# A change to a kernel

A Trainium2 kernel in Tile for eight cores. Each change is traced through the code before it is run; then its result is given, and at the end why.

## The inputs

From the reference program:

~~~python
D_MODEL = 2048
BATCH = 1
SEQ = 256
DEPTH = 1
GDN_HEADS = 8
GDN_DK = 128
GDN_DV = 128
GDN_CONV = 4
GDN_CHUNK = 64
FOX_HEADS = 8
FOX_DH = 128
FOX_BLOCK = 128
MEM_LEN = 256
MEM_HEADS = 4
MEM_DH = 256
D_FF = 4 * D_MODEL
N_BRANCH = 3
EPS = 1e-6
GDN_QK = GDN_HEADS * GDN_DK
GDN_V = GDN_HEADS * GDN_DV
GDN_QKV = 2 * GDN_QK + GDN_V
FOX_W = FOX_HEADS * FOX_DH
MEM_W = MEM_HEADS * MEM_DH
IN_SPLITS = (GDN_QKV, GDN_V, GDN_HEADS, GDN_HEADS, FOX_W, FOX_W, FOX_W, FOX_HEADS, MEM_W, N_BRANCH * D_MODEL)
D_IN = 2 * GDN_QK + 2 * GDN_V + 2 * GDN_HEADS + 3 * FOX_W + FOX_HEADS + MEM_W + N_BRANCH * D_MODEL
kernel_name = "hybrid_gdn_fox_memory_block"
_drawn_inputs = setup_float32
def setup_float32(seed: int = 0) -> dict:
    key = jax.random.key(0)
    ks = jax.random.split(key, 24)
    L, D = DEPTH, D_MODEL
    nrm = lambda k, shape, fan_in: jax.random.normal(k, shape, jnp.float32) * (fan_in ** -0.5)
    gain = lambda k, shape: 1.0 + 0.02 * jax.random.normal(k, shape, jnp.float32)
    a_log = jnp.log(jax.random.uniform(ks[5], (L, GDN_HEADS), jnp.float32, 1.0, 16.0))
    dt = jnp.exp(jax.random.uniform(ks[6], (L, GDN_HEADS), jnp.float32, np.log(1e-3), np.log(1e-1)))
    dt_bias = dt + jnp.log(-jnp.expm1(-dt))
    return {
        "x": jax.random.normal(ks[0], (BATCH, SEQ, D), jnp.float32),
        "mem": jax.random.normal(ks[1], (BATCH, MEM_LEN, D), jnp.float32),
        "g_mix": gain(ks[2], (L, D)),
        "w_in": nrm(ks[3], (L, D, D_IN), D),
        "conv_w": nrm(ks[4], (L, GDN_CONV, GDN_QKV), GDN_CONV),
        "a_log": a_log,
        "dt_bias": dt_bias,
        "gdn_norm_g": gain(ks[7], (L, GDN_DV)),
        "fox_b_f": jax.random.uniform(ks[8], (L, FOX_HEADS), jnp.float32, 1.0, 4.0),
        "fox_q_norm": gain(ks[9], (L, FOX_DH)),
        "fox_k_norm": gain(ks[10], (L, FOX_DH)),
        "g_mem": gain(ks[11], (L, D)),
        "w_mem_kv": nrm(ks[12], (L, D, 2 * MEM_W), D),
        "mem_q_norm": gain(ks[13], (L, MEM_DH)),
        "mem_k_norm": gain(ks[14], (L, MEM_DH)),
        "w_up_gdn": nrm(ks[15], (L, GDN_V, D), GDN_V),
        "w_up_fox": nrm(ks[16], (L, FOX_W, D), FOX_W),
        "w_up_mem": nrm(ks[17], (L, MEM_W, D), MEM_W),
        "w_out": nrm(ks[18], (L, D, D), D),
        "g_mlp": gain(ks[19], (L, D)),
        "w_ff1": nrm(ks[20], (L, D, D_FF), D),
        "w_ff2": nrm(ks[21], (L, D_FF, D), D_FF),
    }
def setup_float32(seed=0):
    import zlib
    import numpy as np
    out = dict(_drawn_inputs(seed))
    spreads = {}
    factors = {'g_mix': 4.197,
     'gdn_norm_g': 8.0,
     'fox_q_norm': 8.0,
     'fox_k_norm': 8.0,
     'g_mem': 8.0,
     'mem_q_norm': 8.0,
     'mem_k_norm': 8.0,
     'g_mlp': 3.354}
    for name, (base, spread) in spreads.items():
        noise = np.random.default_rng([zlib.crc32(name.encode()), seed]).standard_normal(out[name].shape)
        drawn = base * np.exp(spread * noise) if base else spread * noise
        out[name] = __import__('jax').numpy.asarray(drawn.astype(out[name].dtype))
    for name, factor in factors.items():
        out[name] = (out[name] * factor).astype(out[name].dtype)
    return out
def setup_inputs():
    return {k: jnp.asarray(v).astype(jnp.bfloat16) for k, v in setup_float32(0).items()}
~~~

## The kernel

This version passes the check below. Parts that the changes do not touch are left out, as marked.

~~~python
import numpy as np
import ml_dtypes
import concourse.bass as bass
from concourse import mybir
from concourse.replica_groups import get_hbm_peer
AF = mybir.ActivationFunctionType
ALU = mybir.AluOpType
AX = mybir.AxisListType
BF = mybir.dt.bfloat16
F32 = mybir.dt.float32
ALL = ("core_a", "core_b", "hbm")
EPS = 1e-6
# ... lines 13 to 34 left out
        J, I = i[:, None], i[None, :]
        b[:, 3 + l] = (I // (2 * w) == J // (2 * w)) & ((I // w) % 2 == 1) & ((J // w) % 2 == 0)
    return f, b.astype(ml_dtypes.bfloat16)
def kernel(tc, ins, outs):
    nc = tc.nc
    V, S, G, T, D = nc.vector, nc.scalar, nc.gpsimd, nc.tensor, nc.sync
# ... lines 41 to 43 left out
    btab_d = nc.inline_tensor(btab_np, name="btab")
# ... lines 45 to 47 left out
    with tc.sbuf_pool(name="sb", bufs=1) as sb, tc.psum_pool(name="pb", bufs=3) as pb, \
            tc.psum_pool(name="pg", bufs=3) as pg, tc.psum_pool(name="po", bufs=2) as po:
        def st(shape, dt, name, **kw):
            return sb.tile(shape, dt, name=name, **kw)
        def big(name):
            return pb.tile([128, 512], F32, name=name, tag="big")
        def chain(name, shape=None, dt=F32):
            return pg.tile(shape or [128, 512], dt, name=name, tag="chain")
# ... lines 56 to 62 stand in the diff
            if len(loads) >= window:
                tc.add_manual_dep(i, loads[-window].name, dep_sync, reason="load window")
            loads.append(i)
        pid = D.partition_id()
        par = pid % 2
        mine, theirs = par * 1024, 1024 - par * 1024
        hp = (pid // 2) * 256
        pidT = T.partition_id()
        own = (pidT % 2) * 128
        oth = 128 - own
        def rows_of(src, r0, n, c0, w):
            return src[bass.ds(r0, n), bass.ds(c0, w)].rearrange("(a p) f -> p a f", p=128)
        win, wkv = ins["w_in"][0], ins["w_mem_kv"][0]
        btab = st([128, 10, 128], BF, "btab")
        ftab = st([128, 4, 128], F32, "ftab")
# ... lines 78 to 104 stand in the diff
        S.dma_start(out=rowb[13:14, :], in_=ins["fox_q_norm"][:, :])
        S.dma_start(out=rowb[14:15, :], in_=ins["fox_k_norm"][:, :])
        S.dma_start(out=rowb[15:17, :], in_=ins["mem_q_norm"][0].rearrange("(a f) -> a f", f=128))
        S.dma_start(out=rowb[17:19, :], in_=ins["mem_k_norm"][0].rearrange("(a f) -> a f", f=128))
        S.dma_start(out=rowb[19:21, :], in_=ins["g_mlp"][0].rearrange("(a f) -> a f", f=128))
        hb = st([128, 3], BF, "hb")
        for j, k in enumerate(("a_log", "dt_bias", "fox_b_f")):
            S.dma_start(out=hb[:, j:j + 1], in_=ins[k][:, :].to_broadcast([128, 1]))
        ld(ftab[:], ftab_d[:, :, :])
        ld(btab[:, 1:, :], btab_d[:, 1:, :])
        mt = st([128, 2, 1024], BF, "mt", tag="mt")
        ld(mt[:], ins["mem"][0][:, bass.ds(mine, 1024)].rearrange("(t p) f -> p t f", p=128))
        Wm = st([128, 8, 3, 256], BF, "Wm", tag="wm")
        ld(Wm[:, :, 1, :], rows_of(wkv, mine, 1024, hp, 256))
        ld(Wm[:, :, 0, :], rows_of(win, mine, 1024, hp + 7192, 256))
        ld(Wm[:, :, 2, :], rows_of(wkv, mine, 1024, hp + 1024, 256))
        Wz = st([128, 8, 4, 256], BF, "Wz", tag="wz")
        for j, c0 in enumerate((3072, 6160, 4112, 5136)):
# ... lines 123 to 130 stand in the diff
            for i, r0 in enumerate((mine, theirs)):
                ld(Wg[b][:, 8 * i:8 * i + 8, :], rows_of(win, r0, 1024, pid * 256 + (8216 + 2048 * b), 256))
        def load_ff1(j, tag):
            t = st([128, 8, 1024], BF, f"W1{j}", tag=tag)
            for i in range(4):
                r0 = 1024 * j + 256 * i
                ld(t[:, 2 * i:2 * i + 2, :], ins["w_ff1"][0, r0:r0 + 256, :].rearrange("(a p) f -> p a f", p=128))
# ... lines 138 to 147 stand in the diff
            return tc.collective(replica_groups=[list(range(8))], shared_outs=[t[:] for t in bufs], sems=n)
        def gather(cc, sems, dst, src, a2a=False):
            sem = sems.pop(0)
            pat = dict(rearrange="R p S f -> S p R f") if a2a else dict(repeat="R p f -> S p R f")
            inc = cc.remote_dma_broadcast_einops(dst, src, remote_sem=sem, **pat)
            cc.wait_inc(sem, inc, acquire=[dst])
        def swap(cc, sems, pairs):
            use = [sems.pop(0) for _ in pairs]
            for arm in tc.SwitchCoreId([mybir.EngineType.Pool], n=128):
                p = get_hbm_peer(arm.pa)
                for sem, (dst, src) in zip(use, pairs):
# ... lines 159 to 166 stand in the diff
            onesf = st([128, 128], F32, "onesf")
            V.memset(onesf[:], 1.0)
# ... lines 169 to 171 left out
            def powr(dst, src, scale, eps, e=-0.5):
                n = src.shape[-1]
                G.tensor_scalar(dst, src, scale, eps, op0=ALU.mult, op1=ALU.add)
# ... lines 175 to 180 stand in the diff
                T.transpose(ps[:], src[:], btab[:n, 0, :n])
                V.tensor_copy(dst, ps[:])
            def transposed(src, dst, g0, name):
                for i in range(2):
                    ps = chain(f"tp{name}{i}", [128, 4, 256], BF)
                    for kb in range(4):
                        for tt in range(2):
                            c = (4 * i + kb) * 128
# ... lines 189 to 202 stand in the diff
                             start=kb == 0, stop=kb == 7)
# ... lines 204 to 242 stand in the diff
            for tt in range(2):
                T.matmul(rbp[:, tt * 128:tt * 128 + 128], lhsT=rst[:, tt:tt + 1].to_broadcast([128, 128]),
# ... lines 245 to 278 stand in the diff
            V.tensor_reduce(s6[:].rearrange("p t c -> p (t c)"), s24[:].rearrange("p t c h -> p (t c) h"), axis=AX.X, op=ALU.add)
            sv = st([128, 2, 3], F32, "sv")
            V.tensor_tensor(sv[:], s6[:], rx.unsqueeze(2).to_broadcast([128, 2, 3]), op=ALU.mult)
            beta = st([128, 2], F32, "beta")
            sp = st([128, 2, 2], F32, "sp")
            V.tensor_scalar(sp[:, :, 0], sv[:, :, 1], hbf[:, 1:2], None, op0=ALU.add)
            V.tensor_scalar(sp[:, :, 1], sv[:, :, 2], hbf[:, 2:3], -1.0, op0=ALU.add, op1=ALU.mult)
# ... lines 286 to 288 left out
            S.activation(ea[:], hbf[:, 0:1], AF.Exp)
            S.activation(ab[:], ab[:], AF.Exp, scale=-1.0)
            S.activation(ab[:], ab[:], AF.Ln, bias=1.0)
            V.scalar_tensor_tensor(sp[:], sp[:], 0.0, ab[:], op0=ALU.max, op1=ALU.add)
            gd = st([128, 2], F32, "gd")
            V.tensor_scalar(gd[:], sp[:, :, 0], ea[:], -1.0, op0=ALU.mult, op1=ALU.mult)
            spf = sp[:, :, 1]
# ... lines 296 to 309 stand in the diff
                return ps
            for w, act in ((1, MT), (0, XT)):
                ps = chain(f"mqk{w}")
                for tt in range(2):
                    proj_n(act, lambda kb: Wm[:, kb, w, :], 256, tt, ps[:, tt * 256:tt * 256 + 256])
                d = mS[:, 512 * w:512 * w + 512]
                S.copy(d[:, 0:256], ps[:, 0:256])
                V.tensor_copy(d[:, 256:512], ps[:, 256:512])
# ... lines 318 to 349 stand in the diff
                             start=True, stop=True)
            nq = st([128, 4], F32, "nq")
            V.tensor_scalar(nq[:], nqk[:], 4 * EPS, None, op0=ALU.add)
            r2b = st([128, 2], F32, "r2b")
            V.reciprocal(r2b[:], nq[:, 0:2])
            V.tensor_tensor(r2b[:], r2b[:], beta[:], op=ALU.mult)
# ... lines 356 to 358 left out
            kq = chain("kq", [128, 3, 128])
# ... lines 360 to 366 left out
            swap(cc, sems, [(zvR[:], zvS[:]), (fR[:], fS[:])])
# ... lines 368 to 380 left out
            for l in range(1, 7):
                for tt in range(2):
# ... lines 383 to 390 left out
                    n = st([128, 2, 128], BF, f"TN{l}{tt}", tag=f"TN{tt}", bufs=2)
                    lo = 0 if l < 6 else 1
                    V.tensor_tensor(n[:, lo:, :], t[:, lo:, :], ps[:, lo:2, :], op=ALU.subtract)
                    TA[tt] = n
            BT = st([128, 128], BF, "BT")
# ... lines 396 to 402 stand in the diff
            vtp = small("vtp", [128, 2, 128], BF)
            for tt in range(2):
                T.transpose(vtp[:, tt, :], v2[:, tt * 128:tt * 128 + 128], ident)
# ... lines 406 to 408 left out
            fp = small("fp", [128, 3, 128])
            T.matmul(fp[:, 0, :], lhsT=spf[:, 0:1].to_broadcast([128, 128]), rhs=Up, start=True, stop=True)
# ... lines 411 to 419 left out
            for tt in range(2):
# ... lines 421 to 425 left out
                for j in range(2):
                    S.activation(junk[:, :128], f[:, 128 * j:128 * j + 128], AF.Square, scale=rx[:, tt:tt + 1],
                                 accum_out=fst[:, tt, j:j + 1])
                v = st([128, 128], BF, f"Vf{tt}")
                S.activation(v[:], ps[:, 128:256], AF.Copy, scale=rx[:, tt:tt + 1])
                Vf.append(v)
                t = st([128, 128], F32, f"zt{tt}")
                S.activation(t[:], ps[:, 0:128], AF.Tanh, scale=hr[:, tt, :])
# ... lines 434 to 440 stand in the diff
            V.tensor_tensor(fr[:], fr[:], rx.unsqueeze(2).to_broadcast([128, 2, 2]), op=ALU.mult)
            ftp = small("ftp", [128, 2, 256], BF)
            for tt in range(2):
                fn = st([128, 2, 128], BF, f"fn{tt}")
# ... lines 445 to 458 stand in the diff
                p = st([128, n], BF, "p" + name)
                V.tensor_scalar(p[:], e[:], sm[:], None, op0=ALU.mult)
                return p
            ptp = small("ptp", [128, 3, 128], BF)
            for tt in range(2):
                n = 128 * (tt + 1)
                lp = small(f"lp{tt}", [128, 256])
                T.matmul(lp[:, :n], lhsT=fqT[:, tt * 128:tt * 128 + 128], rhs=fkT[:, :n], start=True, stop=True)
                lg = st([128, n], F32, f"lg{tt}")
                V.tensor_tensor(lg[:], lp[:, :n], fb[:, tt:2 * tt + 1, :].rearrange("p a f -> p (a f)"), op=ALU.add)
# ... lines 469 to 472 left out
            V.tensor_copy(fPT[:], ptp[:])
            fo = small("fo", [128, 256])
# ... lines 475 to 499 stand in the diff
                Vm.append(v)
            mr = st([128, 4], F32, "mr")
            powr(mr[:], mst[:], 1.0 / 256, EPS)
            V.tensor_tensor(mr[:], mr[:], rst[:], op=ALU.mult)
            mT = []
# ... lines 505 to 511 stand in the diff
                t = st([128, 2, 256], BF, f"mT{w}")
                if w == 0:
                    for h in range(2):
                        V.tensor_scalar(t[:, h, :], tp[:, h, :], gmm[:, h:h + 1], None, op0=ALU.mult)
                else:
                    S.copy(t[:], tp[:])
                mT.append(t)
            mpp = small("mpp", [128, 2, 256], BF)
# ... lines 520 to 533 left out
            gather(cc, sems, OT[2][:], omT[:])
# ... lines 535 to 540 left out
            def delta_out(tt):
# ... lines 542 to 544 left out
                else:
                    T.matmul(oa[:], lhsT=PT[:, 2, :], rhs=Z[:, 0, :], start=True, stop=False)
                    T.matmul(oa[:], lhsT=PT[:, 1, :], rhs=Z[:, 1, :], start=False, stop=True)
                c = slice(tt, tt + 1)
                S.activation(junk[:, :128], oa[:], AF.Square, accum_out=ost[:, c])
                V.scalar_tensor_tensor(ost[:, c], ost[:, c], 1.0 / 128, eq[:, c], op0=ALU.mult, op1=ALU.add)
                G.tensor_tensor(orr[:, c], ost[:, c], cst[:, 0:1], op=ALU.pow)
                og = st([128, 128], BF, f"og{tt}")
                V.scalar_tensor_tensor(og[:], oa[:], orr[:, c], zs[tt][:], op0=ALU.mult, op1=ALU.mult)
# ... lines 554 to 560 stand in the diff
            R1 = st([128, 128], BF, "R1")
            V.tensor_tensor(R1[:], Vr[:, 1, :], bz[:], op=ALU.subtract)
            z1 = chain("z1", [128, 128])
            T.matmul(z1[:], lhsT=TA[1][:, 1, :], rhs=R1[:], start=True, stop=True)
# ... lines 565 to 571 stand in the diff
                    ps = big(f"g{b}{cb}")
                    for kb in range(16):
                        T.matmul(ps[:, :256], lhsT=Wg[b][:, kb, cb * 128:cb * 128 + 128], rhs=XT[:, kb, :], start=kb == 0, stop=kb == 15)
                    p = st([128, 256], F32, f"gp{b}{cb}", tag=("ctk", "ctq")[cb])
                    V.tensor_tensor(p[:], ps[:, :256], rbc[:], op=ALU.mult)
                    t = st([128, 256], BF, f"gt{b}{cb}")
                    S.activation(t[:], p[:], AF.Tanh, scale=0.5)
                    gt[b, cb] = t
            xraw = st([128, 2, 256], BF, "xraw")
            ps = small("xrp", [128, 2, 256], BF)
            for kb in range(2):
# ... lines 583 to 611 stand in the diff
                        for r in range(8):
                            T.matmul(ps[:, cb * 128:cb * 128 + 128], lhsT=Wu[b][:, r, cb * 128:cb * 128 + 128],
                                     rhs=OT[b][:, r, hs] if b else OA[h][:, r, :], start=r == 0, stop=r == 7)
                    for cb in range(2):
                        V.scalar_tensor_tensor((acc if b == 1 else tmp)[:, cb, :], gt[b, cb][:, hs], 1.0,
                                               ps[:, cb * 128:cb * 128 + 128], op0=ALU.add, op1=ALU.mult)
# ... lines 618 to 624 stand in the diff
                for cb in range(2):
                    for kb in range(16):
                        T.matmul(ps[:, cb * 128:cb * 128 + 128], lhsT=Wo[:, kb, cb * 128:cb * 128 + 128],
# ... lines 628 to 638 stand in the diff
            sqs = st([128, 2], F32, "sqs")
            V.tensor_copy(sqs[:], sqp[:])
# ... lines 641 to 647 stand in the diff
            rr2 = st([128, 2], F32, "rr2")
            V.tensor_reduce(rr2[:], SQr[:].rearrange("p r f -> p f r"), axis=AX.X, op=ALU.add)
            V.tensor_scalar(rr2[:], rr2[:], 1.0 / 2048, EPS, op0=ALU.mult, op1=ALU.add)
            V.reciprocal(rr2[:], rr2[:])
            x2n = st([128, 2, 256], F32, "x2n", tag="fR")
            for h in range(2):
                xp = small(f"x2p{h}", [128, 256])
# ... lines 655 to 658 left out
            for h in range(2):
                for hbk in range(8):
                    if hbk % 4 == 0:
                        ps = big(f"f1{h}{hbk}")
                    o = (hbk % 4) * 128
                    for kb in range(16):
# ... lines 665 to 687 stand in the diff
                        gather(cc, sems, FO0[:], fin[:].rearrange("p c f -> p (c f)"))
                        D.dma_start(out=out[0, 0:128, :], in_=FO0[:].rearrange("p s f -> p (s f)"))
                    if h == 1 and c:
                        lo = 0 if c == 1 else c
                        F = FO1[c - 1]
                        gather(cc, sems, F[:], fin[:, lo:c + 1, :].rearrange("p c f -> p (c f)"))
                        D.dma_start(out=orows[:, :, lo * 64:c * 64 + 64], in_=F[:])
~~~

## The check

Each version is built for the chip and then run in the instruction-level simulator with its race detector on. The run must end, and the outputs must be finite and agree with the reference within bounds. A version can fail by a data race, a semaphore race, a deadlock, NaN or inf, wrong values, a read of memory that it has not written, or a refusal by the build. The simulator fills memory that was never written with NaN and refuses most reads of bytes that still belong to an earlier tile. Tile gives a tile its slot at its first write; tiles of one tag take their slots in the order in which the code first writes them, while other ready work may be reordered; a deadlock over slots is found when the kernel is built.

## Change 1, to the kernel above

~~~diff
--- before.py
+++ after.py
@@ -56,7 +56,7 @@
         def small(name, shape=None, dt=F32):
             return po.tile(shape or [128, 512], dt, name=name, tag="small")
         loads = []
-        def ld(out_, in_, window=3):
+        def ld(out_, in_, window=2):
             i = D.dma_start(out=out_, in_=in_).ins
             if loads:
                 tc.add_manual_dep(i, loads[-1].name, dep_order, reason="load order")
@@ -78,27 +78,26 @@
         ident = btab[:, 0, :]
         rows = [st([8, 128], BF, f"rows{i}") for i in range(3)]
         rowb = st([21, 128], BF, "rowb")
-        xt = st([128, 2, 2, 1024], BF, "xt", tag="xt")
+        xt = [st([128, 2, 1024], BF, f"xt{i}", tag=f"xt{i}") for i in range(2)]
         Wqkv = st([128, 8, 3, 256], BF, "Wqkv", tag="wa")
         w24 = st([128, 8, 24], BF, "w24")
         S.dma_start(out=btab[:, 0:1, :], in_=btab_d[:, 0:1, :])
         gm3 = ins["g_mix"][0]
         D.dma_start(out=rows[0][:], in_=gm3[bass.ds(mine, 1024)].rearrange("(a f) -> a f", f=128))
         for tt in range(2):
-            ld(xt[:, 0, tt, :], ins["x"][0, tt * 128:tt * 128 + 128, bass.ds(mine, 1024)])
-        ld(Wqkv[:, :, 0, :], rows_of(win, mine, 1024, hp + 1024, 256))
+            ld(xt[0][:, tt, :], ins["x"][0, tt * 128:tt * 128 + 128, bass.ds(mine, 1024)])
         for o, c0, n in ((0, 4096, 16), (16, 7184, 8)):
             D.dma_start(out=w24[:, :, o:o + n],
                         in_=win[bass.ds(mine, 1024), c0:c0 + n].rearrange("(a p) f -> p a f", p=128))
+        D.dma_start(out=rowb[0:12, :].rearrange("(k s) f -> k s f", s=3),
+                    in_=ins["conv_w"][0].rearrange("k (s f) -> k s f", s=3)[:, :, bass.ds(pid * 128, 128)])
+        ld(Wqkv[:, :, 0, :], rows_of(win, mine, 1024, hp + 1024, 256))
+        D.dma_start(out=rows[2][:], in_=ins["g_mem"][0][bass.ds(mine, 1024)].rearrange("(a f) -> a f", f=128))
+        ld(Wqkv[:, :, 1, :], rows_of(win, mine, 1024, hp, 256))
+        ld(Wqkv[:, :, 2, :], rows_of(win, mine, 1024, hp + 2048, 256))
         D.dma_start(out=rows[1][:], in_=gm3[bass.ds(theirs, 1024)].rearrange("(a f) -> a f", f=128))
         for tt in range(2):
-            ld(xt[:, 1, tt, :], ins["x"][0, tt * 128:tt * 128 + 128, bass.ds(theirs, 1024)])
-        D.dma_start(out=rows[2][:], in_=ins["g_mem"][0][bass.ds(mine, 1024)].rearrange("(a f) -> a f", f=128))
-        ld(Wqkv[:, :, 1, :], rows_of(win, mine, 1024, hp, 256))
-        for s in range(3):
-            D.dma_start(out=rowb[4 * s:4 * s + 4, :],
-                        in_=ins["conv_w"][0, :, bass.ds(pid * 128 + s * 1024, 128)])
-        ld(Wqkv[:, :, 2, :], rows_of(win, mine, 1024, hp + 2048, 256))
+            ld(xt[1][:, tt, :], ins["x"][0, tt * 128:tt * 128 + 128, bass.ds(theirs, 1024)])
         hot = st([128, 8], F32, "hot")
         D.dma_start(out=hot[:], in_=eye_d[bass.ds(pid, 1), :].to_broadcast([128, 8]))
         S.dma_start(out=rowb[12:13, :], in_=ins["gdn_norm_g"][:, :])
@@ -123,8 +122,6 @@
             ld(Wz[:, :, j, :], rows_of(win, mine, 1024, hp + c0, 256))
         xs = st([128, 2, 256], BF, "xs")
         D.dma_start(out=xs[:], in_=ins["x"][0][:, bass.ds(pid * 256, 256)].rearrange("(t p) f -> p t f", p=128))
-        gz = st([128, 128], BF, "gz")
-        S.dma_start(out=gz[:], in_=ins["gdn_norm_g"][:, :].to_broadcast([128, 128]))
         Wg = [None] * 3
         for b in (1, 2, 0):
             Wg[b] = st([128, 16, 256], BF, f"Wg{b}", tag=f"f{b}")
@@ -138,10 +135,13 @@
             return t
         OT = [None] + [st([128, 8, 256], BF, f"OT{b}", tag=f"ot{b}") for b in (1, 2)]
         OA = [st([128, 8, 128], BF, f"OA{h}", tag=f"oa{h}") for h in range(2)]
-        scR = st([128, 2, 24], F32, "scR")
+        scR = st([128, 50], F32, "scR")
         kR = st([128, 256], BF, "kR")
         qvR = st([128, 2, 256], BF, "qvR")
-        mR = st([128, 1282], F32, "mR", tag="mR")
+        mR = st([128, 1024], F32, "mR", tag="mR")
+        mvR = st([128, 258], F32, "mvR")
+        YT = st([128, 2, 8, 256], BF, "YT")
+        X2 = st([128, 2, 8, 256], BF, "X2")
         zvR = st([128, 2, 256], BF, "zvR")
         fR = st([128, 2, 256], F32, "fR", tag="fR")
         def collective(bufs, n):
@@ -159,8 +159,8 @@
                     cc.remote_dma(dst, src, remote_sem=sem, pid=p.peer_pid, routing_id=p.peer_routing_id,
                                   dma_engine_mask=p.peer_dma_mask)
             for sem, (dst, _) in zip(use, pairs):
-                cc.wait_inc(sem, bin(p.peer_dma_mask).count("1"), acquire=[dst])
-        with collective([OT[1], OT[2], *OA, scR, kR, qvR, mR, zvR, fR], 10) as cc:
+                cc.wait_inc(sem, bin(p.peer_dma_mask).count("1"), acquire=[dst], expected_ns=2000)
+        with collective([OT[1], OT[2], *OA, scR, kR, qvR, mR, mvR, zvR, fR, YT, X2], 15) as cc:
             sems = list(cc.sems)
             ones = st([128, 128], BF, "ones")
             V.memset(ones[:], 1.0)
@@ -175,6 +175,11 @@
                 o = 0 if e < 0 else 4
                 G.tensor_tensor(dst, dst, cst[:, o:o + n], op=ALU.pow)
             gx = st([128, 24], F32, "gx")
+            warm = st([128, 512], BF, "warm", tag="ctv")
+            V.memset(warm[:], 0.0)
+            wp = small("wp")
+            for _ in range(9):
+                T.matmul(wp[:], lhsT=warm[:, 0:128], rhs=warm[:], start=True, stop=True)
             def gcols(src, dst, name):
                 n = src.shape[0]
                 ps = small("gp" + name, [128, n], BF)
@@ -189,14 +194,20 @@
                             T.transpose(ps[:, kb, tt * 128:tt * 128 + 128], src[:, tt, c:c + 128], ident)
                     d = dst[:, 4 * i:4 * i + 4, :]
                     g = gx[:, g0 + 4 * i:g0 + 4 * i + 4]
-                    if i == 0:
-                        V.tensor_tensor(d, ps[:], g.unsqueeze(2).to_broadcast([128, 4, 256]), op=ALU.mult)
-                    else:
-                        for kb in range(4):
+                    for kb in range(4):
+                        if kb % 2 == 0:
+                            V.tensor_scalar(d[:, kb, :], ps[:, kb, :], g[:, kb:kb + 1], None, op0=ALU.mult)
+                        else:
                             S.activation(d[:, kb, :], ps[:, kb, :], AF.Copy, scale=g[:, kb:kb + 1])
             XT = st([128, 16, 256], BF, "XT", tag="xT")
             gcols(rows[0], gx[:, 0:8], "a")
-            transposed(xt[:, 0], XT[:, 0:8, :], 0, "x0")
+            transposed(xt[0], XT[:, 0:8, :], 0, "x0")
+            scS = st([128, 50], F32, "scS")
+            junk = st([128, 1024], BF, "junk")
+            jund = st([128, 1024], BF, "jund", tag="mt")
+            S.activation(junk[:], xt[0][:, 0, :], AF.Square, accum_out=scS[:, 48:49])
+            V.scalar_tensor_tensor(jund[:], xt[0][:, 1, :], 1.0, xt[0][:, 1, :], op0=ALU.mult, op1=ALU.mult,
+                                   accum_out=scS[:, 49:50])
             def proj_t(j, off, ps):
                 for kb in range(8):
                     T.matmul(ps[:, :256], lhsT=Wqkv[:, kb, j, bass.ds(off, 128)], rhs=XT[:, kb, :],
@@ -204,39 +215,35 @@
                 return ps
             def add_t(ps, rec):
                 T.matmul(ps, lhsT=ident, rhs=rec, start=False, stop=True, skip_group_check=True)
-            kS = st([128, 256], BF, "kS")
-            S.copy(kS[:], proj_t(0, oth, chain("kP"))[:, :256])
             sc = small("sc", [128, 2, 24])
             for tt in range(2):
                 for kb in range(8):
                     T.matmul(sc[:, tt, :], lhsT=XT[:, kb, tt * 128:tt * 128 + 128], rhs=w24[:, kb, :],
                              start=kb == 0, stop=kb == 7)
-            scS = st([128, 2, 24], F32, "scS")
-            V.tensor_copy(scS[:], sc[:])
+            V.tensor_copy(scS[:, 0:48], sc[:].rearrange("p t c -> p (t c)"))
+            swap(cc, sems, [(scR[:], scS[:])])
+            kS = st([128, 256], BF, "kS", tag="kS")
+            S.copy(kS[:], proj_t(0, oth, chain("kP"))[:, :256])
             kps = proj_t(0, own, big("kps"))
-            swap(cc, sems, [(kR[:], kS[:]), (scR[:], scS[:])])
+            swap(cc, sems, [(kR[:], kS[:])])
             qvS = st([128, 2, 256], BF, "qvS")
             S.copy(qvS[:, 0, :], proj_t(1, oth, chain("qP"))[:, :256])
             V.tensor_copy(qvS[:, 1, :], proj_t(2, oth, chain("vP"))[:, :256])
             qps = proj_t(1, own, big("qps"))
             vps = proj_t(2, own, big("vps"))
-            ssq = st([128, 2, 2], F32, "ssq")
-            junk = st([128, 1024], BF, "junk")
-            for i in range(2):
-                for tt in range(2):
-                    S.activation(junk[:], xt[:, i, tt, :], AF.Square, accum_out=ssq[:, tt, i:i + 1])
             swap(cc, sems, [(qvR[:], qvS[:])])
-            gcols(rows[1], gx[:, 8:16], "b")
-            gcols(rows[2], gx[:, 16:24], "m")
             gc = st([128, 21], F32, "gc")
             gcols(rowb, gc[:], "r")
+            dw = st([128, 12, 128], BF, "dw")
+            G.tensor_tensor(dw[:], btab[:, 0:1, :].to_broadcast([128, 12, 128]),
+                            gc[:, 0:12].unsqueeze(2).to_broadcast([128, 12, 128]), op=ALU.mult)
             gqk = st([128, 1], F32, "gqk")
             V.tensor_scalar(gqk[:], gc[:, 13:14], gc[:, 14:15], 128.0 ** -0.5, op0=ALU.mult, op1=ALU.mult)
             gmm = st([128, 2], F32, "gmm")
             V.tensor_tensor(gmm[:], gc[:, 15:17], gc[:, 17:19], op=ALU.mult)
             V.tensor_scalar(gmm[:], gmm[:], 256.0 ** -0.5, None, op0=ALU.mult)
             rst = st([128, 4], F32, "rst")
-            V.tensor_tensor(rst[:, 0:2], ssq[:, :, 0], ssq[:, :, 1], op=ALU.add)
+            V.tensor_tensor(rst[:, 0:2], scS[:, 48:50], scR[:, 48:50], op=ALU.add)
             powr(rst[:, 0:2], rst[:, 0:2], 1.0 / 2048, EPS)
             rx, rm = rst[:, 0:2], rst[:, 2:4]
             rbp = small("rbp", [128, 256])
@@ -245,34 +252,26 @@
                          rhs=ftab[:, 0, :], start=True, stop=True)
             rbc = st([128, 256], F32, "rbc")
             V.tensor_copy(rbc[:], rbp[:])
-            def conv_silu(ps, row, name):
-                cp = st([128, 259], F32, "cp" + name, tag="cp" + name)
-                V.memset(cp[:, 0:3], 0.0)
+            def conv_silu(ps, j, name):
+                cp = st([128, 260], BF, "cp" + name)
+                G.memset(cp[:, 0:3], 0.0)
                 V.tensor_tensor(cp[:, 3:259], ps[:, :256], rbc[:], op=ALU.mult)
-                c = st([128, 256], F32, "cv" + name, tag="cv" + name)
-                if name == "v":
-                    G.tensor_scalar(c[:], cp[:, 0:256], gc[:, row:row + 1], None, op0=ALU.mult)
-                    for i in range(1, 4):
-                        m = st([128, 256], F32, f"cm{i}", tag="cm")
-                        G.tensor_scalar(m[:], cp[:, i:i + 256], gc[:, row + i:row + i + 1], None, op0=ALU.mult)
-                        G.tensor_tensor(c[:], c[:], m[:], op=ALU.add)
-                else:
-                    V.tensor_scalar(c[:], cp[:, 0:256], gc[:, row:row + 1], None, op0=ALU.mult)
-                    for i in range(1, 4):
-                        V.scalar_tensor_tensor(c[:], cp[:, i:i + 256], gc[:, row + i:row + i + 1], c[:], op0=ALU.mult, op1=ALU.add)
+                c = chain("cv" + name)
+                for i in range(4):
+                    T.matmul(c[:, :256], lhsT=dw[:, 3 * i + j, :], rhs=cp[:, i:i + 256], start=i == 0, stop=i == 3)
                 t = st([128, 256], F32, "ct" + name, tag="ct" + name)
-                S.activation(t[:], c[:], AF.Tanh, scale=0.5)
-                o = st([128, 256], BF, "cs" + name)
-                V.scalar_tensor_tensor(o[:], t[:], 1.0, c[:], op0=ALU.add, op1=ALU.mult)
+                S.activation(t[:], c[:, :256], AF.Tanh, scale=0.5)
+                o = st([128, 256], BF, "cs" + name, tag="cs" + name)
+                V.scalar_tensor_tensor(o[:], t[:], 1.0, c[:, :256], op0=ALU.add, op1=ALU.mult)
                 return o
             add_t(kps[:, :256], kR[:])
-            k2 = conv_silu(kps, 4, "k")
+            k2 = conv_silu(kps, 1, "k")
             hbf = st([128, 3], F32, "hbf")
             V.tensor_copy(hbf[:], hb[:])
             hr = st([128, 2, 1], F32, "hr")
             V.tensor_scalar(hr[:, :, 0], rx, 0.5, None, op0=ALU.mult)
             s24 = st([128, 2, 3, 8], F32, "s24")
-            V.tensor_tensor(s24[:].rearrange("p t c h -> p t (c h)"), scS[:], scR[:], op=ALU.add)
+            V.tensor_tensor(s24[:].rearrange("p t c h -> p (t c h)"), scS[:, 0:48], scR[:, 0:48], op=ALU.add)
             V.tensor_tensor(s24[:].rearrange("p t c h -> p (t c) h"), s24[:].rearrange("p t c h -> p (t c) h"),
                             hot[:].unsqueeze(1).to_broadcast([128, 6, 8]), op=ALU.mult)
             s6 = st([128, 2, 3], F32, "s6")
@@ -296,14 +295,30 @@
             S.activation(beta[:], sv[:, :, 0], AF.Tanh, scale=0.5)
             V.tensor_scalar(beta[:], beta[:], 0.5, 0.5, op0=ALU.mult, op1=ALU.add)
             Up = ftab[:, 1, :]
-            gm = st([128, 2, 128], F32, "gm")
+            gm = st([128, 2, 128], F32, "gm", tag="gm")
             for tt in range(2):
                 V.tensor_scalar(gm[:, tt, :], ftab[:, 2, :], gd[:, tt:tt + 1], None, op0=ALU.mult)
+            dp = small("dp", [128, 3, 128])
+            T.matmul(dp[:, 0, :], lhsT=gm[:, 0, :], rhs=Up, start=True, stop=True)
+            T.matmul(dp[:, 1, :], lhsT=gm[:, 1, :], rhs=Up, start=True, stop=True)
+            T.matmul(dp[:, 2, :], lhsT=gm[:, 0, :], rhs=onesf[:], start=True, stop=False)
+            T.matmul(dp[:, 2, :], lhsT=gd[:, 1:2].to_broadcast([128, 128]), rhs=Up, start=False, stop=True)
+            dte = st([128, 3, 128], F32, "dte")
+            S.activation(dte[:], dp[:], AF.Exp)
+            dts = st([128, 2, 128], F32, "dts")
+            V.tensor_tensor(dts[:], dte[:, 0:2, :], btab[:, 1:2, :].to_broadcast([128, 2, 128]), op=ALU.mult)
+            V.tensor_tensor(dte[:, 0:2, :], dte[:, 0:2, :], btab[:, 2:3, :].to_broadcast([128, 2, 128]), op=ALU.mult)
+            add_t(qps[:, :256], qvR[:, 0, :])
+            q2 = conv_silu(qps, 0, "q")
+            add_t(vps[:, :256], qvR[:, 1, :])
+            v2 = conv_silu(vps, 2, "v")
             MT = st([128, 8, 256], BF, "MT", tag="MT")
+            gcols(rows[2], gx[:, 16:24], "m")
             transposed(mt, MT[:], 16, "m")
-            mS = st([128, 1282], F32, "mS", tag="mS")
-            for tt in range(2):
-                S.activation(junk[:], mt[:, tt, :], AF.Square, accum_out=mS[:, 1280 + tt:1281 + tt])
+            mS = st([128, 1024], F32, "mS", tag="xt0")
+            mvS = st([128, 258], F32, "mvS")
+            for tt in range(2):
+                S.activation(junk[:], mt[:, tt, :], AF.Square, accum_out=mvS[:, 256 + tt:257 + tt])
             def proj_n(act, rhs, n, tt, ps):
                 for kb in range(8):
                     T.matmul(ps[:, :n], lhsT=act[:, kb, tt * 128:tt * 128 + 128], rhs=rhs(kb), start=kb == 0, stop=kb == 7)
@@ -318,32 +333,22 @@
             ps = chain("mvP")
             for tt in range(2):
                 proj_n(MT, lambda kb: Wm[:, kb, 2, bass.ds(oth, 128)], 128, tt, ps[:, tt * 128:tt * 128 + 128])
-            S.copy(mS[:, 1024:1280], ps[:, 0:256])
-            add_t(qps[:, :256], qvR[:, 0, :])
-            add_t(vps[:, :256], qvR[:, 1, :])
-            dp = small("dp", [128, 3, 128])
-            T.matmul(dp[:, 0, :], lhsT=gm[:, 0, :], rhs=Up, start=True, stop=True)
-            T.matmul(dp[:, 1, :], lhsT=gm[:, 1, :], rhs=Up, start=True, stop=True)
-            T.matmul(dp[:, 2, :], lhsT=gm[:, 0, :], rhs=onesf[:], start=True, stop=False)
-            T.matmul(dp[:, 2, :], lhsT=gd[:, 1:2].to_broadcast([128, 128]), rhs=Up, start=False, stop=True)
-            dte = st([128, 3, 128], F32, "dte")
-            S.activation(dte[:], dp[:], AF.Exp)
-            q2 = conv_silu(qps, 0, "q")
-            swap(cc, sems, [(mR[:], mS[:])])
-            v2 = conv_silu(vps, 8, "v")
-            dts = st([128, 2, 128], F32, "dts")
-            dti = st([128, 2, 128], F32, "dti")
-            V.tensor_tensor(dts[:], dte[:, 0:2, :], btab[:, 1:2, :].to_broadcast([128, 2, 128]), op=ALU.mult)
-            V.tensor_tensor(dti[:], dte[:, 0:2, :], btab[:, 2:3, :].to_broadcast([128, 2, 128]), op=ALU.mult)
+            S.copy(mvS[:, 0:256], ps[:, 0:256])
+            ps = small("mvO")
+            for tt in range(2):
+                proj_n(MT, lambda kb: Wm[:, kb, 2, bass.ds(own, 128)], 128, tt, ps[:, tt * 128:tt * 128 + 128])
+            mvo = st([128, 256], F32, "mvo")
+            V.tensor_copy(mvo[:], ps[:, 0:256])
+            swap(cc, sems, [(mR[:], mS[:]), (mvR[:], mvS[:])])
             zvS = st([128, 2, 256], BF, "zvS")
-            fS = st([128, 2, 256], F32, "fS", tag="fS")
+            fS = st([128, 2, 256], F32, "fS", tag="mt")
             for tt in range(2):
                 ps = proj_n(XT, lambda kb: Wz[:, kb, :, bass.ds(oth, 128)], 512, tt, big(f"zP{tt}"))
                 V.tensor_copy(zvS[:, tt, :], ps[:, 0:256])
                 S.copy(fS[:, tt, :], ps[:, 256:512])
             nqk = small("nqk", [128, 4])
             for idx, a in ((0, k2), (2, q2)):
-                sq = st([128, 256], BF, f"sq{idx}")
+                sq = st([128, 256], BF, f"sq{idx}", tag=f"sq{idx}")
                 S.activation(sq[:], a[:], AF.Square)
                 for tt in range(2):
                     T.matmul(nqk[:, idx + tt:idx + tt + 1], lhsT=sq[:, tt * 128:tt * 128 + 128], rhs=ones[:, 0:1],
@@ -396,7 +401,7 @@
             PT = st([128, 3, 128], BF, "PT")
             V.scalar_tensor_tensor(BT[:], kk[:, 2, :], r2b[:, 0:1], dte[:, 2, :], op0=ALU.mult, op1=ALU.mult)
             for tt in range(2):
-                V.scalar_tensor_tensor(PT[:, tt, :], kq[:, tt, :], r2b[:, tt:tt + 1], dti[:, tt, :], op0=ALU.mult, op1=ALU.mult)
+                V.scalar_tensor_tensor(PT[:, tt, :], kq[:, tt, :], r2b[:, tt:tt + 1], dte[:, tt, :], op0=ALU.mult, op1=ALU.mult)
             V.scalar_tensor_tensor(PT[:, 2, :], kq[:, 2, :], r2b[:, 0:1], dte[:, 2, :], op0=ALU.mult, op1=ALU.mult)
             rinv = st([128, 2], F32, "rinv")
             powr(rinv[:], nq[:, 0:2], 0.25, 0.0, e=0.5)
@@ -434,7 +439,6 @@
                 z = st([128, 128], F32, f"zz{tt}")
                 V.tensor_scalar(z[:], ps[:, 0:128], hr[:, tt, :], None, op0=ALU.mult)
                 V.scalar_tensor_tensor(z[:], t[:], 1.0, z[:], op0=ALU.add, op1=ALU.mult)
-                G.tensor_tensor(z[:], z[:], gz[:], op=ALU.mult)
                 zs.append(z)
             fr = st([128, 2, 2], F32, "fr")
             powr(fr[:].rearrange("p a b -> p (a b)"), fst[:].rearrange("p a b -> p (a b)"), 1.0 / 128, EPS)
@@ -445,14 +449,14 @@
                 for j in range(2):
                     V.tensor_scalar(fn[:, j, :], fraw[tt][:, 128 * j:128 * j + 128], fr[:, tt, j:j + 1], None, op0=ALU.mult)
                     T.transpose(ftp[:, j, tt * 128:tt * 128 + 128], fn[:, j, :], ident)
-            fqT = st([128, 256], BF, "fqT")
-            fkT = st([128, 256], BF, "fkT")
+            fqT = st([128, 256], BF, "fqT", tag="fqT")
+            fkT = st([128, 256], BF, "fkT", tag="fkT")
             V.tensor_scalar(fqT[:], ftp[:, 0, :], gqk[:], None, op0=ALU.mult)
             S.copy(fkT[:], ftp[:, 1, :])
             def softmax(lg, n, name):
                 mx = st([128, 1], F32, "mx" + name)
                 V.tensor_reduce(mx[:], lg, axis=AX.X, op=ALU.max, negate=True)
-                e = st([128, n], F32, "e" + name)
+                e = st([128, n], F32, "e" + name, tag="ef1" if name[0] == "f" else "e" + name)
                 sm = st([128, 1], F32, "sm" + name)
                 S.activation(e[:], lg, AF.Exp, bias=mx[:], accum_out=sm[:])
                 V.reciprocal(sm[:], sm[:])
@@ -475,25 +479,22 @@
             T.matmul(fo[:, 0:128], lhsT=Vf[0][:], rhs=fPT[:, 0, :], start=True, stop=True)
             T.matmul(fo[:, 128:256], lhsT=Vf[0][:], rhs=fPT[:, 1, :], start=True, stop=False)
             T.matmul(fo[:, 128:256], lhsT=Vf[1][:], rhs=fPT[:, 2, :], start=False, stop=True)
-            obT = st([128, 256], BF, "obT")
+            obT = st([128, 256], BF, "obT", tag="obT")
             S.copy(obT[:], fo[:])
             gather(cc, sems, OT[1][:], obT[:])
-            V.tensor_tensor(rm, mS[:, 1280:1282], mR[:, 1280:1282], op=ALU.add)
+            V.tensor_tensor(rm, mvS[:, 256:258], mvR[:, 256:258], op=ALU.add)
             powr(rm, rm, 1.0 / 2048, EPS)
             mst = st([128, 4], F32, "mst")
             mraw = mS[:, 0:1024].rearrange("p (a f) -> p a f", a=4)
             for w in (1, 0):
                 d = slice(512 * w, 512 * w + 512)
-                G.tensor_tensor(mraw[:, 2 * w:2 * w + 2, :].rearrange("p a f -> p (a f)"), mS[:, d], mR[:, d], op=ALU.add)
+                V.tensor_tensor(mraw[:, 2 * w:2 * w + 2, :].rearrange("p a f -> p (a f)"), mS[:, d], mR[:, d], op=ALU.add)
                 for tt in range(2):
                     S.activation(junk[:, :256], mraw[:, 2 * w + tt, :], AF.Square, scale=rst[:, 2 * w + tt:2 * w + tt + 1],
                                  accum_out=mst[:, 2 * w + tt:2 * w + tt + 1])
             Vm = []
-            ps = small("mvO")
-            for tt in range(2):
-                proj_n(MT, lambda kb: Wm[:, kb, 2, bass.ds(own, 128)], 128, tt, ps[:, tt * 128:tt * 128 + 128])
-            va = st([128, 256], F32, "va")
-            V.tensor_tensor(va[:], ps[:, 0:256], mR[:, 1024:1280], op=ALU.add)
+            va = st([128, 256], F32, "va", tag="gm")
+            V.tensor_tensor(va[:], mvo[:], mvR[:, 0:256], op=ALU.add)
             for tt in range(2):
                 v = st([128, 128], BF, f"Vm{tt}")
                 S.activation(v[:], va[:, tt * 128:tt * 128 + 128], AF.Copy, scale=rm[:, tt:tt + 1])
@@ -505,7 +506,7 @@
             for w in range(2):
                 tp = small(f"mtp{w}", [128, 2, 256], BF)
                 for tt in range(2):
-                    n = st([128, 256], BF, f"mn{w}{tt}")
+                    n = st([128, 256], BF, f"mn{w}{tt}", tag="mn", bufs=2)
                     V.tensor_scalar(n[:], mraw[:, 2 * w + tt, :], mr[:, 2 * w + tt:2 * w + tt + 1], None, op0=ALU.mult)
                     for h in range(2):
                         T.transpose(tp[:, h, tt * 128:tt * 128 + 128], n[:, h * 128:h * 128 + 128], ident)
@@ -554,7 +555,7 @@
                 otp = chain(f"otp{tt}", [128, 128], BF)
                 T.transpose(otp[:], og[:], ident)
                 oaT = st([128, 128], BF, f"oaT{tt}")
-                V.tensor_copy(oaT[:], otp[:])
+                V.tensor_scalar(oaT[:], otp[:], gc[:, 12:13], None, op0=ALU.mult)
                 gather(cc, sems, OA[tt][:], oaT[:])
             bz = chain("bz", [128, 128])
             T.matmul(bz[:], lhsT=BT[:], rhs=Z[:, 0, :], start=True, stop=True)
@@ -565,7 +566,8 @@
             V.tensor_copy(Z[:, 1, :], z1[:])
             delta_out(0)
             delta_out(1)
-            transposed(xt[:, 1], XT[:, 8:16, :], 8, "x1")
+            gcols(rows[1], gx[:, 8:16], "b")
+            transposed(xt[1], XT[:, 8:16, :], 8, "x1")
             gt = {}
             for b in (1, 2, 0):
                 for cb in range(2):
@@ -583,29 +585,25 @@
                 for tt in range(2):
                     T.transpose(ps[:, kb, tt * 128:tt * 128 + 128], xs[:, tt, kb * 128:kb * 128 + 128], ident)
             S.copy(xraw[:], ps[:])
-        Wut = st([128, 24, 256], BF, "Wut", tag="wm")
-        Wu = [Wut[:, 8 * b:8 * b + 8, :] for b in range(3)]
-        for b, k in ((1, "w_up_fox"), (2, "w_up_mem"), (0, "w_up_gdn")):
-            ld(Wu[b], ins[k][0].rearrange("(a p) f -> p a f", p=128))
-        Wo = st([128, 16, 256], BF, "Wo", tag="wo")
-        for i in range(2):
-            ld(Wo[:, 8 * i:8 * i + 8, :], ins["w_out"][0, 1024 * i:1024 * i + 1024, :].rearrange("(a p) f -> p a f", p=128))
-        W1 = [load_ff1(0, "wa"), load_ff1(1, "wz")]
-        W2 = []
-        for j in range(4):
-            t = st([128, 2, 2048], BF, f"W2{j}", tag=("f1", "f2", "f0", "wm")[j])
+            Wut = st([128, 24, 256], BF, "Wut", tag="wm")
+            Wu = [Wut[:, 8 * b:8 * b + 8, :] for b in range(3)]
+            for b, k in ((1, "w_up_fox"), (2, "w_up_mem"), (0, "w_up_gdn")):
+                ld(Wu[b], ins[k][0].rearrange("(a p) f -> p a f", p=128))
+            Wo = st([128, 16, 256], BF, "Wo", tag="wo")
             for i in range(2):
-                ld(t[:, i, :], ins["w_ff2"][0, 256 * j + 128 * i:256 * j + 128 * i + 128, :])
-            W2.append(t)
-        YT = st([128, 2, 8, 256], BF, "YT", tag="xt")
-        X2 = st([128, 2, 8, 256], BF, "X2", tag="xT")
-        with collective([YT, X2], 4) as cc:
-            sems = list(cc.sems)
+                ld(Wo[:, 8 * i:8 * i + 8, :], ins["w_out"][0, 1024 * i:1024 * i + 1024, :].rearrange("(a p) f -> p a f", p=128))
+            W1 = [load_ff1(0, "wa"), load_ff1(1, "wz")]
+            W2 = []
+            for j in range(4):
+                t = st([128, 2, 2048], BF, f"W2{j}", tag=("f1", "f2", "f0", "wm")[j])
+                for i in range(2):
+                    ld(t[:, i, :], ins["w_ff2"][0, 256 * j + 128 * i:256 * j + 128 * i + 128, :])
+                W2.append(t)
             for h in range(2):
                 hs = slice(h * 128, h * 128 + 128)
-                yb = st([128, 2, 128], BF, f"yb{h}")
-                acc = st([128, 2, 128], F32, f"ya{h}", tag="cvk")
-                tmp = st([128, 2, 128], F32, f"yt{h}", tag="cvq")
+                yb = st([128, 2, 128], BF, f"yb{h}", tag=("csk", "csq")[h])
+                acc = st([128, 2, 128], F32, f"ya{h}", tag="ctk")
+                tmp = st([128, 2, 128], F32, f"yt{h}", tag="ctq")
                 for b in (1, 2, 0):
                     ps = big(f"u{b}{h}")
                     for cb in range(2):
@@ -618,7 +616,7 @@
                     if b != 1:
                         V.tensor_tensor((yb if b == 0 else acc)[:], acc[:], tmp[:], op=ALU.add)
                 gather(cc, sems, YT[:, h], yb[:].rearrange("p a f -> p (a f)"))
-            x2 = st([128, 2, 2, 128], F32, "x2", tag="fS")
+            x2 = st([128, 2, 2, 128], F32, "x2", tag="mt")
             sqp = small("sqp", [128, 2])
             for h in range(2):
                 ps = big(f"wo{h}")
@@ -628,11 +626,11 @@
                                  rhs=YT[:, h, kb // 2, (kb % 2) * 128:(kb % 2) * 128 + 128], start=kb == 0, stop=kb == 15)
                 V.scalar_tensor_tensor(x2[:, h, :, :], ps[:, :256].rearrange("p (a f) -> p a f", a=2), 0.5,
                                        xraw[:, :, h * 128:h * 128 + 128], op0=ALU.mult, op1=ALU.add)
-                hh = st([128, 2, 128], BF, f"hh{h}")
+                hh = st([128, 2, 128], BF, f"hh{h}", tag=("sq0", "sq2")[h])
                 for cb in range(2):
                     V.tensor_scalar(hh[:, cb, :], x2[:, h, cb, :], gc[:, 19 + cb:20 + cb], None, op0=ALU.mult)
                 gather(cc, sems, X2[:, h], hh[:].rearrange("p a f -> p (a f)"))
-                s2 = st([128, 2, 128], BF, f"s2{h}")
+                s2 = st([128, 2, 128], BF, f"s2{h}", tag=("kS", "obT")[h])
                 S.activation(s2[:], x2[:, h, :, :], AF.Square)
                 for cb in range(2):
                     T.matmul(sqp[:, h:h + 1], lhsT=s2[:, cb, :], rhs=ones[:, 0:1], start=cb == 0, stop=cb == 1)
@@ -641,7 +639,7 @@
         SQr = st([128, 8, 2], F32, "SQr")
         PR = st([128, 8, 8, 64], BF, "PR", tag="wo")
         FO0 = st([128, 8, 256], BF, "FO0", tag="ot1")
-        FO1 = [st([128, 8, n], BF, f"FO1{i}", tag=("mt", "MT", "ot2")[i]) for i, n in enumerate((128, 64, 64))]
+        FO1 = [st([128, 8, n], BF, f"FO1{i}", tag=("MT", "ot2", "xt1")[i]) for i, n in enumerate((128, 64, 64))]
         with collective([SQr, PR, FO0, *FO1], 13) as cc:
             sems = list(cc.sems)
             gather(cc, sems, SQr[:], sqs[:])
@@ -665,23 +663,23 @@
                         T.matmul(ps[:, o:o + 128], lhsT=W1[kb // 8][:, kb % 8, hbk * 128:hbk * 128 + 128],
                                  rhs=X2[:, h, kb // 2, (kb % 2) * 128:(kb % 2) * 128 + 128], start=kb == 0, stop=kb == 15)
                     if hbk % 4 == 3:
-                        r = st([128, 512], F32, f"rl{h}{hbk}", tag=("mS", "mR")[hbk // 4])
+                        r = st([128, 512], F32, f"rl{h}{hbk}", tag=("xt0", "mR")[hbk // 4])
                         S.activation(r[:], ps[:], AF.Relu)
                         V.tensor_tensor(HT[h][:, hbk - 3:hbk + 1, :].rearrange("p a f -> p (a f)"), r[:], r[:], op=ALU.mult)
             for h in range(2):
-                fin = st([128, 4, 64], BF, f"fin{h}")
+                fin = st([128, 4, 64], BF, f"fin{h}", tag=("fqT", "fkT")[h])
                 orows = out[0, h * 128:h * 128 + 128, :].rearrange("p (s f) -> p s f", s=8)
                 for c in range(4):
                     ps = big(f"f2{h}{c}")
                     for j in range(8):
                         rhs = W2[j // 2][:, j % 2, :].rearrange("p (s c f) -> p s c f", s=8, c=4)[:, :, c, :]
                         T.matmul(ps[:], lhsT=HT[h][:, j, :], rhs=rhs, start=j == 0, stop=j == 7)
-                    pbf = st([128, 8, 64], BF, f"pbf{h}{c}", tag=("cpk", "cpq", "cpv")[(4 * h + c) % 3])
+                    pbf = st([128, 8, 64], BF, f"pbf{h}{c}", tag=("ef1", "em0", "em1")[(4 * h + c) % 3])
                     S.copy(pbf[:, 0:4, :].rearrange("p a f -> p (a f)"), ps[:, 0:256])
                     V.tensor_copy(pbf[:, 4:8, :].rearrange("p a f -> p (a f)"), ps[:, 256:512])
                     P = PR[:, h * 4 + c]
                     gather(cc, sems, P, pbf[:], a2a=True)
-                    s = st([128, 64], F32, f"sm{h}{c}")
+                    s = st([128, 64], F32, f"sm{h}{c}", tag="sm", bufs=2)
                     V.tensor_reduce(s[:], P.rearrange("p r f -> p f r"), axis=AX.X, op=ALU.add)
                     V.scalar_tensor_tensor(fin[:, c, :], s[:], rr2[:, h:h + 1], x2n[:, h, c * 64:c * 64 + 64], op0=ALU.mult, op1=ALU.add)
                     if h == 0 and c == 3:
~~~

### Trace

1. Hunk by hunk.
- `ld` window goes from 3 to 2.
- `xt` is split into two tiles, tags xt0 and xt1. The loads are reordered, and three conv_w DMAs become one into `rowb[0:12, :]` viewed "(k s) f -> k s f".
- `gz` goes.
- `scR` becomes [128, 50]. `mR` is cut to 1024. `mvR` is new. `YT` and `X2` move up without tags.
- The first collective has 15 semaphores. `wait_inc` gets `expected_ns`.
- Warm-up matmuls use `warm` (tag ctv) and PSUM small "wp".
- `transposed` alternates V and S.
- x squares go into `scS[:, 48:50]`, through `junk` and a new `jund` with tag "mt".
- The swaps are split and `dw` is added. `rst` comes from scS and scR. The conv runs on TensorE in chain tiles, with row index 3i+j.
- dp, q2 and v2 move ahead of MT. `mS` takes tag xt0, `mvS` and `mvo` are new, and `fS` takes tag mt.
- `dti` folds into `dte`. The gdn gain moves to `oaT` through `gc[:, 12:13]`.
- `gcols(rows[1])` moves late. The second collective folds into the first.
- Many late tiles take older tags: yb, acc, tmp, x2, hh, s2, FO1, rl, fin, pbf, sm.

2. Semaphores. The pops in the first collective are scR 1, kR 1, qvR 1, mR and mvR 2, zvR and fR 2, which makes 7. The gathers are OT[1], OT[2], OA[0] and OA[1] (11), then YT twice and X2 twice (15). `collective([...], 15)` matches. All thirteen destination tiles stand in the list.

3. Conv rows. Row 3k+s of rowb holds tap k of section s, and `dw[:, 3 * i + j, :]` with j = 1, 0, 2 for k, q, v reads the same order. In the old layout row 4s+k served k at 4, q at 0 and v at 8, so the index change is consistent. cp columns 0:3 come from the memset and 3:259 from the multiply. The taps read i:i+256, at most 259, so column 259 is never read.

4. Does the merged DMA address rowb correctly? Its SBUF side is `rowb[0:12, :].rearrange("(k s) f -> k s f", s=3)`: dim 0 steps three partitions, count 4, and dim 1 steps one partition, count 3. The Trainium skill's DMA page warns that a non-leading SBUF dim stepping whole partitions builds but mis-addresses, because the partition comes from dim 0 alone. On that reading rows 1, 2, 4, 5, 7, 8, 10 and 11 stay unwritten and the transpose in `gcols(rowb, ...)` reads them. This is an open fault at run time; whether the simulator models it is not shown.

5. Tag xt0: xt[0] is 2·1024·2 = 4096 bytes and mS is 1024·4 = 4096 bytes. The readers of xt[0] are the "x0" transposes and the two squares. mS is first written by the mqk copies, later in the code. No reader of xt[0] follows mS, so this hand-over is sound provided those squares can run.

6. Can the second square run? It is `V.scalar_tensor_tensor(jund[:], xt[0][:, 1, :], ..., accum_out=scS[:, 49:50])`, and jund has `tag="mt"` in pool sb with bufs=1. The tag's earlier tile is `mt = st([128, 2, 1024], BF, "mt", tag="mt")`, first written by `ld(mt[:], ...)`. That load stands in the unchanged load section, well before jund. First writes of one tag keep code order, so mt holds the single slot and jund's first write must wait until every accessor of mt has finished.

7. Who reads mt? The readers are `transposed(mt, MT[:], 16, "m")` and `S.activation(junk[:], mt[:, tt, :], AF.Square, accum_out=mvS[...])`. Both stand after `v2 = conv_silu(vps, 2, "v")`, far behind jund in the code. Being later does not yet make a cycle, because ready work may be reordered. The question is whether these readers need anything that jund's instruction produces.

8. Forward from jund. It writes scS column 49. `swap(cc, sems, [(scR[:], scS[:])])` sends the whole of scS, and `V.tensor_tensor(rst[:, 0:2], scS[:, 48:50], scR[:, 48:50], op=ALU.add)` reads that column directly as well. `powr` then finishes rst, and `rx` is `rst[:, 0:2]`. The rbp matmul reads `rst[:, tt:tt + 1]`, rbc copies rbp, and conv_silu multiplies by rbc into cp. So rbp, rbc, cp and the conv matmuls cannot start before jund's write.

9. Backward from the readers of mt. The "m" transposes write chain tiles tpm0 and tpm1. The chain order in code is tpx00, tpx01, kP, qP, vP, cvk, cvq, cvv, tpm0, tpm1. With three slots tpm0 is not first written before cvk, cvq and cvv, and each of those needs rbc.

10. A second route runs without the chain tag. The evacuation in `transposed` multiplies by `gx[:, 16:24]`, produced by `gcols(rows[2], gx[:, 16:24], "m")`. That uses small tile "gpm" in a pool of two. The small order has wp, gpa, sc, gpr, rbp and dp before gpm, apart from any left-out lines. rbp needs rst, and dp needs gd, which comes from sp, sv and rx. Hence gpm's first write also follows work that waits on rst. The old code ran `gcols(rows[2], gx[:, 16:24], "m")` ahead of rbp and had no jund.

11. The loop closes: jund waits for mt's slot. mt's release waits for the tpm0 transposes and their evacuation. Those wait for cvk through cvv and for gpm. Those wait for rbc and rst, rst waits for scS[:, 49:50], and jund's own instruction writes that column. Reordering cannot break it, since every edge is a data dependence, a first-write order within a tag or the wait for mt's single slot. Moving jund ahead of mt would break the code order of tag "mt". The cycle is certain at scheduling, before anything runs.

12. Remaining places. `warm` on tag ctv is read only by its nine matmuls, before ctv's next tile, so it closes. `fS` on mt follows jund and only lengthens the queue. `x2` on mt comes after fS has been sent. pbf rotates over ef1, em0 and em1, whose softmax readers end earlier. FO1 on MT, ot2 and xt1 comes after the last printed readers: the projections, the OT[2] matmuls and the x1 transposes. `oaT` scaled by `gc[:, 12:13]` uses rowb row 12, loaded by `ins["gdn_norm_g"]`; after the transpose the partition is the feature, so the gain is right.

13. Weighing. Two faults stand out. The conv_w DMA's partition stepping would appear only at run time, as unwritten rows of rowb, and rests on how the DMA side is modelled. The slot cycle on tag "mt" is fixed by printed lines and is met when the kernel is built, so it ranks first. The forecast is a deadlock found over the slot that jund and mt share.

Verdict before the run: it deadlocks (chance of passing: 7 in 100).

### Result

The version deadlocked.

~~~text
concourse.bass_interp.DeadlockException: Deadlock detected!
Tile jund_238 (needed by I-240, InstTensorScalarPtr from kernel.py::209) is waiting for a slot of tag 'mt' of pool 'sb' (bufs=1); all of that tag's slots are held by mt_148.
Tile zP0_1176 (needed by I-1177, InstMatmult from kernel.py::324) is waiting for a slot of tag 'big' of pool 'pb' (bufs=3); all of that tag's slots are held by kps_400, qps_560, vps_569.
Tile Wut_2021 (needed by I-2022, InstDMACopy from kernel.py::60) is waiting for a slot of tag 'wm' of pool 'sb' (bufs=1); all of that tag's slots are held by Wm_150.
If the tiles on a line above must be live at the same time, raise bufs= for their tag or give some of them another tag.
Core 0, ins I-259, BassTileSwitchBlock from kernel.py::156 deadlocked waiting for instruction I-240, InstTensorScalarPtr from kernel.py::209 to complete in instruction I-259
Core 0, ins I-388, InstRemoteWaitInc from kernel.py::162 deadlocked waiting for instruction I-381, InstRemoteDMAHostgenTriggerAnt from kernel.py::159 to start in instruction I-388
Core 0, ins I-388, InstRemoteWaitInc from kernel.py::162 deadlocked waiting for instruction I-293, InstRemoteDMAHostgenTriggerAnt from kernel.py::159 to start in instruction I-388
~~~

## Trying a fix

Step 11 found this cycle: `jund_238`, needed by I-240, waits for tag 'mt' (bufs=1), held by `mt_148`; swap block I-259 waits on I-240. The repair needs a slot without earlier unfinished readers: tag "MT", whose tile `MT` is written later, supplies it without growth.

~~~diff
--- before.py
+++ after.py
@@ -205,5 +205,5 @@
             scS = st([128, 50], F32, "scS")
             junk = st([128, 1024], BF, "junk")
-            jund = st([128, 1024], BF, "jund", tag="mt")
+            jund = st([128, 1024], BF, "jund", tag="MT")
             S.activation(junk[:], xt[0][:, 0, :], AF.Square, accum_out=scS[:, 48:49])
             V.scalar_tensor_tensor(jund[:], xt[0][:, 1, :], 1.0, xt[0][:, 1, :], op0=ALU.mult, op1=ALU.mult,
~~~

`jund` becomes the first tile of tag "MT" and has one accessor, the square, which needs only `xt[0]`. `MT` then waits for that square alone. The slot stays 4096 bytes, since `jund` takes 2048. `fS` and `x2` follow the readers of `mt`, so they close. The lines about `zP0` and `Wut` should vanish as consequences. What remains is the partition view in the `conv_w` DMA, the bf16 convolution and anything else that the deadlock hid. Chance of passing: 84 in 100.

The patched version was refused by the build.

~~~text
ValueError: I-126: the build refuses the DMA traced at kernel.py:92. Dim 1 of its destination access pattern on rowb_115, [[384, 4], [128, 3], [1, 128]] ([step, count] in elements), steps 1 partition, but only dim 0's step may select partitions of SB. Step partitions in dim 0 only: reorder the other side of the copy instead, or issue one DMA for each step of dim 1.
~~~

### A second try, on top of the first

The deadlock over tag 'mt' is no longer reported; the build now refuses another fault, which the first one hid. I-126, kernel.py:92, is the merged `conv_w` load that step 4 doubted. On `rowb_115` the pattern is [[384, 4], [128, 3], [1, 128]]: a partition row holds 128 elements, so dim 0 steps three partitions and dim 1 steps one. The change brought in the view `"(k s) f -> k s f"`. The convolution needs tap k of section s in row 3k+s, and `rowb[0:12, :]` as it stands is those rows in order. A row of `conv_w` holds 3072 elements, which is three sections of 1024, so on the DRAM side k and s merge into 12 rows of step 1024. Merging there supplies one load whose partitions come from dim 0 alone; one load per tap would also do.

~~~diff
--- before.py
+++ after.py
@@ -90,6 +90,6 @@
             D.dma_start(out=w24[:, :, o:o + n],
                         in_=win[bass.ds(mine, 1024), c0:c0 + n].rearrange("(a p) f -> p a f", p=128))
-        D.dma_start(out=rowb[0:12, :].rearrange("(k s) f -> k s f", s=3),
-                    in_=ins["conv_w"][0].rearrange("k (s f) -> k s f", s=3)[:, :, bass.ds(pid * 128, 128)])
+        D.dma_start(out=rowb[0:12, :],
+                    in_=ins["conv_w"][0].rearrange("k (s f) -> k s f", s=3).rearrange("k s f -> (k s) f")[:, bass.ds(pid * 128, 128)])
         ld(Wqkv[:, :, 0, :], rows_of(win, mine, 1024, hp + 1024, 256))
         D.dma_start(out=rows[2][:], in_=ins["g_mem"][0][bass.ds(mine, 1024)].rearrange("(a f) -> a f", f=128))
~~~

The destination becomes 12 partitions of 128 elements, and the source 12 rows of step 1024 with 128 elements taken at `pid * 128`. Row 3k+s matches `dw[:, 3 * i + j, :]`. The merge of the leading dims is legal because 3072 is 3 times 1024. No other printed load steps partitions in a later SBUF dim. The space total, the bf16 convolution and the races have not been tested by a completed run. Chance of passing: 85 in 100.

The patched version passed the check.

The run confirms that the patched version builds and passes; it was not run on a chip. The patch cures both faults and keeps the second square and the single `conv_w` load. It gives up no overlap that the program had: `MT` now follows `jund`, but its transposes already waited for `rbc`, which needs the same square. The `tag="MT"` line alone removes the deadlock but does not pass: the build then refuses the `conv_w` load. No further printed place needs mending.

## Why change 1 failed

By the check's text, tiles of one tag are first written in code order. With one slot, the later tile's first write also waits for the earlier tile's last use. Before the change, the x squares wrote untagged `junk`, and no printed tile took tag "mt" between `mt` and its readers.

Second rule, from the build's refusal: only dim 0 of an SBUF DMA pattern may step partitions. The three old loads into `rowb[4 * s:4 * s + 4, :]` kept it.

On a chip. The build stops while the instructions are being ordered, so no program exists and nothing reaches a chip.

The trace in hindsight. The forecast was right, by the true cause. Steps 6 to 9 decided it; step 11 names the very slot of the message. Step 10's second route, and in step 11 the words "and their evacuation" and "and for gpm", are false as parts of the cycle: the evacuation reads `tpm0` and `gx`, not `mt`, and `tpm0` and `tpm1` can take the slots that `cvk` and `cvq` leave, so `gpm` does not hold the release of `mt`. The route through tag "chain" closes the cycle alone. Step 8 is too wide on `cp`: the memset of its first three columns needs nothing from `rst`, and only the multiply waits. The totals in step 2 hold on recount.

Step 1 is false in one item: "Many late tiles take older tags" includes sm, but `tag="sm", bufs=2` is a tag with no earlier printed tile, shared by the eight `s` tiles.

Step 12's closing of `em0` and `em1` rests on left-out lines.

Step 4's doubt was sound: the first try's run refused that very access pattern. But "an open fault at run time" and step 13's "would appear only at run time" are false for this check, because the build refuses the load once the deadlock is gone. Its eight rows are counted rightly under the DMA page's rule. In the patched version the destination is `rowb[0:12, :]`, so dim 0 alone selects the partition, and row 3k+s still holds tap k of section s.

To carry over. When a scratch tile is given the tag of a single-slot tile that is written earlier and read later, check whether the earlier tile's readers need anything that the scratch tile's instruction produces, its `accum_out` included, and follow first-write order through the other shared tags. When loads are merged into one, check also that only dim 0 of the SBUF side steps partitions, and do the regrouping on the DRAM side.
